# A change to a kernel

A Trainium2 kernel in raw Bass. Each change is traced through the code before it is run; then its result is given, and at the end why.

## The inputs

From the reference program:

~~~python
D_MODEL = 1024
BATCH = 1
SEQ = 256
DEPTH = 2
HY_WIDTH = D_MODEL // 4
HY_GROUPS = 4
ATT_WIDTH = D_MODEL // 2
ATT_HEADS = 4
ATT_HEAD_DIM = ATT_WIDTH // (2 * ATT_HEADS)
POOL_WINDOWS = (2, 4, 8, 16)
POOL_WIDTH = D_MODEL - HY_WIDTH - ATT_WIDTH
POOL_GROUP = POOL_WIDTH // len(POOL_WINDOWS)
IN_WIDTH = 3 * HY_WIDTH + 3 * ATT_WIDTH + POOL_WIDTH
ROPE_THETA = 500000.0
ROPE_DIM = ATT_HEAD_DIM // 4
Q_BLOCK = 128
HY_EMB = 33
HY_BANDS = (HY_EMB - 1) // 2
HY_FILTER_HIDDEN = 64
HY_DECAY_TARGET = 1e-2
HY_FAST_DECAY = 0.3
HY_SLOW_DECAY = 1.5
HY_SHIFT = 0.0
N_GROUPS = 4
EXPERTS_PER_GROUP = 4
N_EXPERTS = N_GROUPS * EXPERTS_PER_GROUP
TOP_K_IN_GROUP = 2
D_EXPERT = 256
PLE_DIM = 256
LN_EPS = 1e-5
RMS_EPS = 1e-5
DN_ALPHA = (2 * DEPTH) ** 0.25
DN_BETA = (8 * DEPTH) ** -0.25
MEM_LEN = 256
N_MIXERS = 2
N_LAYERS_A = (DEPTH + 1) // 2
N_LAYERS_B = DEPTH // 2
MEM_HEADS = 4
MEM_HEAD_DIM = 128
MEM_W = MEM_HEADS * MEM_HEAD_DIM
CHUNK = 128
A_WIDTH = D_MODEL
def setup_inputs(seed=0):
    out = dict(first_inputs(seed))
    for name, value in second_inputs(seed + 1).items():
        if name != "x":
            out[name + "_2"] = value
    return out
def setup_inputs(seed=0):
    import zlib
    import numpy as np
    out = dict(_drawn_inputs(seed))
    spreads = {}
    factors = {'moe_bgf': 3.57,
     'ple_bg': 3.264,
     'mem_norm_g_2': 2.699,
     'mem_qn_g_2': 3.821,
     'mem_kn_g_2': 4.442,
     'b_q_norm_g_2': 5.398,
     'b_qn_g_2': 4.496,
     'b_kn_g_2': 5.039,
     'moe_b_expert_2': 5.022}
    for name, (base, spread) in spreads.items():
        noise = np.random.default_rng([zlib.crc32(name.encode()), seed]).standard_normal(out[name].shape)
        drawn = base * np.exp(spread * noise) if base else spread * noise
        out[name] = jnp.asarray(drawn.astype(out[name].dtype))
    for name, factor in factors.items():
        out[name] = (out[name] * factor).astype(out[name].dtype)
    return out
~~~

## The kernel

This version passes the check below. Parts that the changes do not touch are left out, as marked.

~~~python
from contextlib import ExitStack
import concourse.bass as bass
from concourse import mybir
F32 = mybir.dt.float32
F32R = mybir.dt.float32r
I32 = mybir.dt.int32
ALU = mybir.AluOpType
ACT = mybir.ActivationFunctionType
X_AXIS = mybir.AxisListType.X
P = 128
T = 256
TB = T // P
D = 1024
DC = D // P
DEPTH = 2
UNIT = 2048
# ... lines 17 to 31 left out
    def tick(self, key):
        self.n += self.step
        self.values[key] = self.n
        return self.sem, self.step
    def at(self, key):
        return self.sem, self.values.get(key, self.step)
# ... lines 38 to 40 left out
    def tick(self):
        return self.sem, 1
    def at(self, p, i=0):
        return self.sem, p * self.per + i + 1
class Stream:
# ... lines 46 to 51 left out
    def landed(self):
        return (self.unit // RING + 1) * 32
    def count(self, ahead):
        return self.unit + ahead
    def early(self, ahead):
        return self.unit + ahead <= 0
OWN = RING + 2 * PARTS + 1
FIRST_TOKENS, TOKENS, MORE_TOKENS, ROWS, MEMORY = OWN + 1, OWN + 2, OWN + 3, OWN + 4, OWN + 5
def last_dense(unit, slot):
    ring = RING if slot < RING else PARTS
    want = slot if slot < RING else (slot - RING) % PARTS
    return [n for n in range(unit - ring, unit) if n % ring == want][0]
class Ring:
    MAIN = 6
# ... lines 66 to 75 left out
        first = more + a[0:6] + [TOKENS, MORE_TOKENS] + a[6:n]
        self.units = first + (a + a)[n:n + 12] + self.fixed * (self.MAIN - 2)
    def landed(self, n):
        return 16 * self.units[0:n + 1].count(self.units[n])
# ... lines 80 to 83 left out
        slot = self.fixed[k]
# ... lines 85 to 93 left out
class PairRing:
    STEPS, FIRST, PAIR = 6, 3, 12
    def __init__(self, unit):
        raw = [(unit + i) % RING for i in range(4)]
        q = [(unit + i) % PARTS for i in (1, 2, 0)]
        r = raw + [a + i for i in q for a in (RING, RING + PARTS)]
        self.unit, self.main = unit, 4 + 6 * (self.STEPS - 1)
        self.units = [r[n % 10] for n in range(self.main)]
# ... lines 102 to 108 stand in the diff
    def base(self, p):
# ... lines 110 to 120 stand in the diff
        same = [i for i in range(k) if self.loop[i] == self.loop[k]]
        if same:
            return self.base(p) + (same[-1] + 1)
        return None
    def last_used(self, passes, slot):
        if slot in self.last:
            return self.base(passes) + (self.last.index(slot) + 1)
        return self.base(passes) + (self.last_in_pair(slot) + 1 - self.PAIR)
# ... lines 129 to 153 left out
def program(nc, A, seen):
    ctx = ExitStack()
    with ctx:
# ... lines 157 to 169 left out
        def sb(name, shape, at, dt=F32, base=[0]):
            names[0] += 1
            return nc.alloc_sbuf_tensor_at(f"{name}_at{names[0]}", shape, dt, offset=at)
# ... lines 173 to 187 left out
        EX = sb("experts", [P, ROWS + 1, UNIT], 16512)
        X = sb("x", [P, TB, D], region(8192))
# ... lines 190 to 235 left out
        RW, RB = small.take("rw", [P, DC, 36]), small.take("route_b", [72, 1])
        GC = small.take("gain_cols", [P, 24])
        at = [0]
# ... lines 239 to 242 left out
        IDENT, LOWER, ONES, IOTA, UPPER1, CMASK = (const(P) for _ in range(6))
# ... lines 244 to 311 left out
        NE, SC, ST_ = 32, 32, 4
        HP, LP = (z.take(n, [P, TB, D], F32R) for n in ("tok_hi2", "tok_lo2"))
        XS1, XS2 = sb("xs1", [P, DC, T], th_at), sb("xs2", [P, DC, 512], th_at + 8192)
# ... lines 315 to 321 stand in the diff
        STS = [z.take(f"sel_t{i}", [P, T], F32R) for i in range(2)]
        TS = sb("products", [P, 512], z.at)
# ... lines 324 to 343 left out
        HF, LF = (z.take(n, [P, TB, D], F32R) for n in ("tok_hi1", "tok_lo1"))
        XF1, XF2 = sb("xs1_f", [P, DC, T], th_at), sb("xs2_f", [P, DC, 512], th_at + 8192)
# ... lines 346 to 349 left out
        early = Space(z_at, 6144)
# ... lines 351 to 354 left out
        SILF, GLUF, ATF = z.take("silu1", [P, 256]), z.take("glu1", [P, 256]), z.take("act_t1", [P, 2, P])
# ... lines 356 to 364 left out
        CUMF = [z.take(f"sums1_{i}", [P, 16 + NF]) for i in range(2)]
        K2F, KLF = z.take("keys1", [P, 2, TB]), z.take("keys_left1", [P, 2, TB])
        GTF, OTHERF = z.take("gate1", [P, 1]), z.take("other_group1", [P, TB, 4])
        wf_ = [z.take(f"wf{i}", [P, TB]) for i in range(8)]
        q1f, q2f = (z.take(n, [P, TB, 4]) for n in ("qa1", "qb1"))
        TABFF, TABL = z.take("tabf1", [P, 24]), z.take("tab1", [P, 24], I32)
        TDF = z.take("done_before1", [P, 8, NF])
        H1_BANKS, N1_BANKS = (2, 3, 4, 5), (6, 7, 4, 5)
        GATHER, MEM_BANKS = (6, 7, 4, 5, 0, 1, 2, 3), (6, 7, 6, 7)
        BK = [ctx.enter_context(nc.psum_tensor(f"bank{i}", [P, 512], F32)) for i in range(8)]
# ... lines 375 to 386 left out
        small_ready = signal("small_ready")
# ... lines 388 to 390 left out
        dve_ready = signal("dve_ready")
        act_ready, pool_ready = signal("act_ready"), signal("pool_ready")
        gathered = signal("gathered")
        class SlotSignals:
            def __init__(self, L):
                def ps(n, per=1):
                    return PassSignal(sem(f"s{L}_{n}"), per)
                self.land = [sem(f"s{L}_land{i}") for i in range({2: ROWS + 1, 3: MEMORY + 1}.get(L, 5))]
# ... lines 399 to 412 left out
        EPG = [4, 4, 8, 8]
        GW, GAIN, H_AT = [8, 8, 10, 10], [None, None, 8, 16], [0, 0, 0, 4]
        FIRST_WIDTH = [UNIT, UNIT, 4 * 320, 8]
# ... lines 416 to 422 stand in the diff
                m.ring = PairRing(s.unit) if L < DEPTH else Ring(s.unit, [ROWS] if L == 2 else [MEMORY, ROWS])
            assert m.ring.unit == s.unit, (L, m.ring.unit, s.unit)
            return m, m.ring
        NR = [20, 20, 36, 36]
        MOE_W = [(A["moe_w1"][0], A["moe_w3"][0], A["moe_w2"][0]), (A["moe_w1"][1], A["moe_w3"][1], A["moe_w2"][1]),
# ... lines 428 to 431 left out
        def _(sp):
            s = Stream()
            after_experts = {}
            def load(dst_src):
                if s.slot() in after_experts:
                    sp.wait_ge(*after_experts.pop(s.slot()))
                elif not s.early(1 - RING):
                    sp.wait_ge(split_half[1], s.count(1 - RING))
                for dst, src in dst_src:
                    sp.dma_start(dst, src).then_inc(raw_in[s.slot()], 16)
# ... lines 442 to 482 left out
                        load_unit(A["b_w_out_2"][0], (r, r + 256), 4, n0, 512)
            def load_pairs(L):
# ... lines 485 to 497 stand in the diff
                        slot, before = ring.units[n], ring.before(n)
                        if before is not None:
                            sp.wait_ge(m.used, before + 1)
                        elif slot < RING:
                            sp.wait_ge(split_half[1], s.count(last_dense(s.unit, slot) + 1 - s.unit))
                        else:
                            sp.wait_ge(unit_used, s.count(last_dense(s.unit, slot) + 1 - s.unit))
# ... lines 505 to 509 left out
                sp.wait_ge(*dve_ready.at(("table", L)))
                passes = sp.value_load(TABL[0:1, 0:1], min_val=4, max_val=6)
# ... lines 512 to 514 left out
                with sp.Fori(ring.FIRST, passes) as p:
                    ids = [expert(p * 4 + (i - 11)) for i in range(6)]
                    for k in range(ring.PAIR):
                        slot, before = ring.loop[k], ring.loop_before(p, k)
                        sp.wait_ge(m.used, ring.base(p) + (ring.last_in_pair(slot) + 1 - ring.PAIR) if before is None else before)
# ... lines 520 to 526 left out
                for i, slot in enumerate(ring.last):
                    sp.wait_ge(m.used, ring.base(end) + (ring.last_in_pair(slot) + 1 - ring.PAIR))
# ... lines 529 to 531 left out
            def load_slots(L):
                w1, w3, w2 = MOE_W[L]
                m, ring = ring_of(L, s)
                per, G = ring.per, ST_
                def up(slot, e, half):
                    src = (w1, w3)[half][bass.ds(e, 1), :, :].rearrange("a (p j) n -> p (a j n)", j=DC)
                    sp.dma_start(place(slot)[:, :], src).then_inc(m.land[slot], 16)
                def down(slot, e):
                    src = w2[bass.ds(e, 1), :, :].rearrange("a (p j) n -> p (a j n)", j=2)
                    sp.dma_start(place(slot)[:, :], src).then_inc(m.land[slot], 16)
# ... lines 542 to 546 left out
                for n in range(ring.MAIN * per):
                    slot, before = ring.units[n], ring.before(n)
                    if before is not None:
                        sp.wait_ge(m.used, before + 1)
                    elif slot == OWN:
                        sp.wait_ge(*(dve_ready.at(("moe_out", 1)) if L == 2 else pturned.at((("mla", 3), 3))))
                    elif slot == ROWS:
                        sp.wait_ge(*(dve_ready.at("aln") if L == 2 else turned.at((("heads_b", 3), 1))))
                    elif slot == MEMORY:
                        sp.wait_ge(*turned.at((("heads_m", 3), 1)))
                    elif slot == FIRST_TOKENS:
                        sp.wait_ge(m.used, per + 2 * G)
                    elif slot in (TOKENS, MORE_TOKENS):
                        sp.wait_ge(unit_used, s.count(0))
# ... lines 561 to 577 left out
            for tb in range(TB):
                sp.dma_start(X[:, tb, :], A["x"][0, tb * P:(tb + 1) * P, :]).then_inc(*x_in[tb].tick("x"))
            for slot, n in enumerate(("ln0_g", "ln0_b")):
                sp.dma_start(ROW[0:1, slot, :], A[n].rearrange("(a n) -> a n", a=1)).then_inc(*first_rows.tick("ln0"))
# ... lines 582 to 588 left out
            for half in range(2):
                a = slice(512 * half, 512 * half + 512)
                for tb in range(TB):
                    sp.wait_ge(*dve_ready.at(("out", half, tb)))
                    sp.dma_start(A["out"][0, tb * P:(tb + 1) * P, a], X[:, tb, a]).then_inc(*out_done.tick((half, tb)))
            sp.wait_ge(*out_done.at((1, TB - 1)))
        @block.gpsimd
        def _(pool):
            ch = Chain(pool, chain_sem["pool"])
            def row(src, slot, a=0):
                n = src.shape[-1]
                pool.dma_start(ROW[:, slot, a:a + n], src.partition_broadcast(P)).then_inc(*rows_in.tick(None))
# ... lines 601 to 606 left out
            def param(kind, key, dst, src):
                pool.dma_start(dst, src).then_inc(*params_in[kind].tick(key))
            pool.dma_start(CS[:, :], A["c_small"]).then_inc(*consts_in.tick("consts"))
            def hyena_params(L):
# ... lines 611 to 633 left out
                param("late", L, BAND[:, :, :, :], A["c_band"])
                param("late", L, INV[:, :, :], A["c_inv"])
                ch.do(pool.memset(PW[:, :, :], 0.0))
                for g in range(4):
                    a = slice(64 * (g % 2), 64 * (g % 2) + 64)
                    param("late", L, PW[a, g // 2, a], A["pool_w"][L][g])
            def route_params(L, name_w, name_b, i):
# ... lines 641 to 647 stand in the diff
                if L >= DEPTH:
                    return
                if L:
                    pool.wait_ge(*act_ready.at(("logits", L - 1)))
# ... lines 652 to 659 left out
            def low_tokens(L, high, low):
                for half in range(2):
# ... lines 662 to 672 stand in the diff
                pool.wait_ge(*scores_ready.at((("att", L), 3)))
                for tb in range(TB):
# ... lines 675 to 678 left out
                low_tokens(L, HF, LF)
                if L == DEPTH - 1:
# ... lines 681 to 698 left out
                if L == DEPTH - 1:
                    pool.wait_ge(*gathered.at((L, 15)))
# ... lines 701 to 766 left out
        def _(pe):
# ... lines 768 to 792 left out
            def unit_by_token(banks, chunk, first, last, w=512, mid=None, src=(TH, TL)):
                hi, lo = src
# ... lines 795 to 839 left out
            def pair_experts(L):
                N, C, G = NR[L], 64, 2
# ... lines 842 to 846 left out
                pe.wait_ge(*dve_ready.at(("rw", L)))
                claim(6, 7)
                for c in range(DC):
                    pe.matmul(BK[6][0:2 * N, 0:T], RWF[:, c, 0:2 * N], TH[:, c, :], start=c == 0, stop=False,
                              skip_group_check=True)
                    ins = pe.matmul(BK[6][0:N, 0:T], RWF[:, c, 0:N], TL[:, c, :], start=False, stop=c == DC - 1,
                                    skip_group_check=True)
                ins.then_inc(*small_ready.tick(("logits", L)))
                def turn_logits():
                    pe.wait_ge(*act_ready.at(("logits", L)))
# ... lines 857 to 859 left out
                    ins.then_inc(*small_ready.tick(("logits_t", L)))
# ... lines 861 to 881 left out
                def first_gather(chunks):
                    for c in chunks:
                        b = GATHER[c]
                        claim(b)
                        gather(BK[b][:, 0:T], c, SELF[:, :, 0:T]).then_inc(*gathered.tick((L, c)))
# ... lines 887 to 895 left out
                def second_gather():
                    pe.wait_ge(*dve_ready.at(("sel2", L)))
                    for c in range(DC):
                        b = (2, 3, 0, 1)[c % 4]
# ... lines 900 to 913 stand in the diff
                    for f in range(2):
                        ins = pe.transpose(BK[bank][:, f * P:(f + 1) * P], GLUF[:, f * P:(f + 1) * P], IDENT)
                    ins.then_inc(*m.at.tick())
                def down(q, slots):
# ... lines 918 to 928 left out
                def scatter_half(half, st, first=False):
                    for tb in range(TB):
                        for y in (YHF, YLF):
                            ins = pe.matmul(BK[2 * tb + half][:, :], st[:, tb * P:(tb + 1) * P],
                                            y[:, half * 512:half * 512 + 512], start=first and y is YHF, stop=False,
                                            skip_group_check=True)
# ... lines 935 to 944 left out
                def landed(n):
                    pe.wait_ge(m.land[ring.pair[ring.units[n]]], ring.landed(n))
                n = 0
                for q in range(ring.STEPS):
                    x, off = (XF1, P * q) if q < 2 else (XF2, P * (q - 2))
                    bank = 6 + q % 2
                    if q == 0:
                        for c in range(4):
                            pe.wait_ge(*xs_at(L, c))
                    if q == 2:
# ... lines 955 to 965 stand in the diff
                    if q >= 1:
                        turn_glu(q - 1, 13 - bank)
                    if q >= 2:
                        scatter(q - 2, STF[q % 2], q == 2)
                    landed(n + 2)
                    up(1, bank, x, off, ring.units[n + 2:n + 4])
# ... lines 972 to 978 left out
                passes = pe.value_load(TABL[0:1, 0:1], min_val=4, max_val=6)
                more = pe.value_load(TABL[0:1, 20:21], min_val=1, max_val=3)
                with pe.Fori(ring.FIRST, passes) as p:
                    a, b, prev, q = p * 2, p * 2 + 1, p * 2 - 1, p - ring.FIRST
                    def ready(k):
                        pe.wait_ge(m.land[ring.pair[ring.loop[k]]], ring.loop_landed(p, k))
                        return ring.loop[k:k + 2]
# ... lines 986 to 995 left out
                    down(prev, ready(0))
                    pe.wait_ge(*m.xs_dve.at(q, 0))
                    gather_two(6, 4)
# ... lines 999 to 1006 stand in the diff
                    up(1, 7, XF1, P, ready(8))
                    down(a, ready(10))
                last = pe.snap(more * 2 + 5)
                turn_glu(last, 7)
                scatter(more * 2 + 4, STF[0])
                mem = L == DEPTH - 1
# ... lines 1013 to 1015 left out
                pe.wait_ge(m.land[ring.pair[ring.last[0]]], ring.last_landed(end))
# ... lines 1017 to 1020 left out
                for half in range(2):
                    pe.wait_ge(*m.yl.at(last, half))
# ... lines 1023 to 1027 left out
            def turn_half(L, half):
                for g in (2 * half, 2 * half + 1):
                    turn(("h1", L), X, DC, [dve_ready.at(("mixed", L, half))], low=g % 2 == 1, groups=(g,), banks=(4, 5, 4, 5))
            def slot_experts(L):
                m, ring = ring_of(L, s)
                N, C, G, per = NR[L], SC, ST_, ring.per
                pe.wait_ge(*params_in["route"].at(L))
                claim(6, 7)
# ... lines 1036 to 1043 stand in the diff
                    for _ in range(n):
                        pe.matmul(BK[bank][:, :], IDENT, CS[:, 0:512], start=True, stop=True)
                logits(0)
# ... lines 1047 to 1057 stand in the diff
                R, lower, ones = BK[6], COUNT2[:, 0:P], COUNT2[:, P:2 * P]
                both = MSEL[:, :, :].rearrange("p b n -> p (b n)")
                pe.matmul(R[:, 0:2 * NE], lower, both, start=True, stop=False, skip_group_check=True)
                pe.matmul(R[:, NE:2 * NE], ones, MSEL[:, 0, :], start=False, stop=True, skip_group_check=True)
                pe.matmul(R[:, 2 * NE:3 * NE], ones, MSEL[:, 0, :], start=False, stop=False, skip_group_check=True)
                pe.matmul(R[:, 2 * NE:3 * NE], ones, MSEL[:, 1, :], start=False, stop=True, skip_group_check=True)\
# ... lines 1064 to 1071 left out
                def first_gather(chunks):
                    for c in chunks:
                        b = GATHER[c]
                        claim(b)
                        gather(BK[b][:, 0:T], c, SEL[:, :, 0:T]).then_inc(*gathered.tick((L, c)))
# ... lines 1077 to 1091 left out
                def second_gather():
                    pe.wait_ge(*dve_ready.at(("sel2", L)))
                    for c in range(DC):
                        b = (2, 3, 0, 1)[c % 4]
                        claim(b)
                        gather(BK[b][:, :], c, SEL).then_inc(*gathered.tick((L, 8 + c)))
                        owner[b] = xs_at(L, 8 + c)
                def up(half, bank, x, off, slots, chunks=range(DC), first=True, last=True):
                    out = BK[bank][:, 256 * half:256 * half + 256]
                    for n, j in enumerate(chunks):
                        for t in range(G):
                            w = place(slots[t])[:, :].rearrange("p (j n) -> p j n", j=DC)[:, j, :]
                            ins = pe.matmul(out[C * t:C * t + C], x[:, j, off + C * t:off + C * t + C], w,
                                            start=first and n == 0, stop=last and n == len(chunks) - 1, skip_group_check=True)
                            if last and n == len(chunks) - 1:
                                ins.then_inc(m.used, 1)
# ... lines 1108 to 1124 left out
                def scatter_half(half, st, first=False):
                    for tb in range(TB):
                        for y in (YH2, YL2):
                            ins = pe.matmul(BK[2 * tb + half][:, :], st[:, tb * P:(tb + 1) * P],
                                            y[:, half * 512:half * 512 + 512], start=first and y is YH2, stop=False,
                                            skip_group_check=True)
# ... lines 1131 to 1136 left out
                for p in range(ring.MAIN):
                    units = ring.units[p * per:p * per + per]
                    x, off = (XS1, P * p) if p < 2 else (XS2, P * (p - 2))
                    bank = 6 + p % 2
                    def landed(k0):
                        for k in range(k0, k0 + G):
# ... lines 1143 to 1158 stand in the diff
                        up(0, bank, x, off, units[0:G])
                        claim(0, 1, 2, 3)
                        scatter(p - 1, STS[p % 2], p == 1)
                    landed(G)
                    up(1, bank, x, off, units[G:2 * G])
# ... lines 1164 to 1172 left out
                with pe.Fori(ring.MAIN, steps) as p:
                    def landed(k0):
                        for k in range(k0, k0 + G):
                            pe.wait_ge(m.land[ring.fixed[k]], ring.loop_landed(p, k))
                    pe.wait_ge(*m.sel.at(p - ring.MAIN))
                    for half, ready in ((0, m.gather_a), (1, m.gather_b)):
                        for c in range(4):
                            ins = gather(BK[6 + half][:, c * P:c * P + P], 4 * half + c, SELL)
                        ins.then_inc(*ready.tick())
# ... lines 1182 to 1193 left out
                last = pe.snap(more + (ring.MAIN - 1))
                for half in range(2):
                    pe.wait_ge(*m.yl.at(last, half))
# ... lines 1197 to 1208 left out
            for L in range(DEPTH):
# ... lines 1210 to 1330 left out
                for j in range(2):
                    for kb, (a, w) in enumerate(((0, P + 8), (P - 8, P + 8))):
                        for i in range(2):
                            g = 2 * j + i
                            ins = pe.matmul(BK[3][64 * i:64 * i + 64, j * T + a:j * T + a + w], UPL[:, kb, 64 * g:64 * g + 64],
                                            BAND[:, kb, g, a:a + w], start=j == 0 and kb == 0, stop=j == 1 and kb == 1,
                                            skip_group_check=True)
# ... lines 1338 to 1565 left out
            def scores(r):
# ... lines 1567 to 1569 left out
                for qb, at0, w, i, bank in cells:
                    q_ = slice(qb * P, qb * P + P)
                    pe.matmul(BK[bank][:, at0:at0 + w], QTN[:, 2 * r + i, q_], KTN[:, 2 * r + i, 0:w], start=qb == 1, stop=False,
                              skip_group_check=True)
                for qb, at0, w, i, bank in cells:
                    q_, part = slice(qb * P, qb * P + P), slice(64 * i, 64 * i + 64)
                    ins = pe.matmul(BK[bank][:, at0:at0 + w], QTR[part, r, q_], KTR[part, r, 0:w], start=False, stop=qb == 0,
                                    skip_group_check=True)
# ... lines 1578 to 1590 left out
            def values(r):
# ... lines 1592 to 1595 left out
                for i in range(2):
                    v_ = slice(256 * (2 * r + i) + P, 256 * (2 * r + i) + 256)
                    pe.matmul(BK[a][:, i * T:i * T + T], KV[:, 0, v_], at_[:, i, 0:2 * P], start=True, stop=False,
                              skip_group_check=True)
                    ins = pe.matmul(BK[a][:, i * T + P:i * T + T], KV[:, 1, v_], at_[:, i, 2 * P:3 * P], start=False, stop=True,
                                    skip_group_check=True)
# ... lines 1602 to 1633 left out
        def _(act):
# ... lines 1635 to 1637 left out
            def split(width=UNIT):
                act.wait_ge(raw_in[s.slot()], s.landed())
                if s.part() in after_experts:
                    act.wait_ge(*after_experts.pop(s.part()))
                if not s.early(1 - PARTS):
                    act.wait_ge(unit_used, s.count(1 - PARTS))
# ... lines 1644 to 1663 left out
            def used(first, j):
                act.wait_ge(unit_used, s.count(first + j + 1 - s.unit))
# ... lines 1666 to 1668 left out
            def pair_experts(L):
                N, G = NR[L], 2
                split()
                turn(("h1", L), DC, TH, banks=H1_BANKS, groups=(2, 3))
# ... lines 1673 to 1680 stand in the diff
                   .then_inc(*act_ready.tick(("logits", L)))
                split()
# ... lines 1683 to 1694 left out
                def tokens(dst, bank, n):
                    act.wait_ge(*gathered.at((L, n)))
                    act.activation(dst, bank, ACT.Copy).then_inc(*xs_even.tick((L, n)))
# ... lines 1698 to 1704 left out
                def silu(bank, used):
                    act.wait_ge(m.used, used)
                    act.activation(SILF[:, :], BK[bank][:, 0:256], ACT.Silu).then_inc(*m.silu.tick())
# ... lines 1708 to 1735 left out
                passes = act.value_load(TABL[0:1, 0:1], min_val=4, max_val=6)
# ... lines 1737 to 1751 left out
                last, end = act.snap(more * 2 + 5), act.snap(more + ring.FIRST)
# ... lines 1753 to 1766 left out
            def slot_experts(L):
                m, ring = ring_of(L, s)
                N, G, per = NR[L], ST_, ring.per
                act.activation(RT[:, 0:1], ZERO, ACT.Sqrt)
                for half in range(2):
                    g = 2 * half
                    act.wait_ge(*turned.at((("h1", L), g)))
                    for i, c in enumerate((2 * g, 2 * g + 1)):
                        ins = act.activation(XT[:, c, :], BK[4][:, i * T:i * T + T], ACT.Copy,
                                             scale=GC[:, GAIN[L] + c:GAIN[L] + c + 1])
                    ins.then_inc(*turn_hi.tick((("h1", L), g)))
                    act.wait_ge(*dve_ready.at(("mixed", L, half)))
                    a = slice(512 * half, 512 * half + 512)
# ... lines 1780 to 1787 stand in the diff
                act.wait_ge(*dve_ready.at(("diff2", L)))
                act.activation(w_[1][:, :], w_[0][:, :], ACT.Exp).then_inc(*act_ready.tick(("exp2", L)))
                act.wait_ge(*params_in["bias"].at(L))
# ... lines 1791 to 1797 stand in the diff
                act.activation(WROW[:, :], BK[1][:, :], ACT.Copy)
                act.activation(RROW[:, :], BK[7][:, 0:T], ACT.Copy).then_inc(*rows_ready.tick(L))
                def silu(p, bank):
                    act.wait_ge(*m.gs.at(p))
                    act.wait_ge(m.used, p * per + 2 * G)
# ... lines 1803 to 1839 left out
            for L in range(DEPTH):
# ... lines 1841 to 1847 left out
                def take(dst, bank, key):
                    act.wait_ge(unit_used, s.count(0))
# ... lines 1850 to 2179 left out
        def _(dve):
# ... lines 2181 to 2216 left out
            def route_low(L):
                N = NR[L]
# ... lines 2219 to 2321 left out
            def pair_experts(L):
                N, E, C, G = NR[L], EPG[L], 64, 2
# ... lines 2324 to 2416 left out
                def tokens(dst, bank, n):
                    dve.wait_ge(*gathered.at((L, n)))
                    dve.tensor_copy(dst, bank).then_inc(*xs_odd.tick((L, n)))
# ... lines 2420 to 2428 left out
                for i in range(4):
                    src, dst = CUMF[i % 2], CUMF[(i + 1) % 2]
# ... lines 2431 to 2469 left out
                def gate(c):
                    c.do(dve.tensor_scalar(EQF[:, :], KROWF[:, :], JP[:, 0:1], None, ALU.is_equal))
                    c.go(dve.tensor_scalar(JP[:, 0:1], JP[:, 0:1], 128.0, None, ALU.add))
                    c.do(dve.tensor_tensor_reduce(TSF[:, :], EQF[:, :], WROWF[:, :], 1.0, 0.0, ALU.mult, ALU.add, GTF[:, 0:1]))
                def places(c, st):
# ... lines 2475 to 2481 stand in the diff
                        dve.wait_ge(*m.yh.at(q, half))
                        a = slice(half * 512, half * 512 + 512)
                        dve.tensor_tensor(YLF[:, a], BK[4 + half][:, :], YHF[:, a].bitcast(F32), ALU.subtract)\
# ... lines 2485 to 2514 left out
                passes = dve.value_load(TABL[0:1, 0:1], min_val=4, max_val=6)
# ... lines 2516 to 2537 left out
                last, end = dve.snap(more * 2 + 5), dve.snap(more + ring.FIRST)
                for q in range(PARTS):
                    after_experts[q] = (m.used, ring.last_used(end, RING + PARTS + q))
                def low_memory(g):
                    dve.wait_ge(*turn_hi.at(("mem", g)))
                    dve.tensor_tensor(XL3[:, 2 * g:2 * g + 2, 0:T], BK[MEM_BANKS[g]][:, :].rearrange("p (c t) -> p c t", c=2),
                                      XH3[:, 2 * g:2 * g + 2, 0:T].bitcast(F32), ALU.subtract).then_inc(*turn_lo.tick(("mem", g)))
# ... lines 2545 to 2571 left out
            def slot_experts(L):
                m, ring = ring_of(L, s)
                N, E, C, G, per = NR[L], EPG[L], SC, ST_, ring.per
# ... lines 2575 to 2637 left out
                def tokens(dst, bank, c, n):
                    dve.wait_ge(*gathered.at((L, n)))
                    dve.tensor_scalar(dst, bank, GCX[:, c:c + 1], None, ALU.mult).then_inc(*xs_odd.tick((L, n)))
                dve.wait_ge(*act_ready.at(("exp2", L)))
                do(dve.tensor_scalar(W[5], W[1], 1.0, None, ALU.add))
# ... lines 2643 to 2653 stand in the diff
                    do(dve.tensor_tensor(dst[:, 16:16 + NE], src[:, 16:16 + NE], src[:, 16 - (1 << i):16 - (1 << i) + NE], ALU.add))
                sums = CUM[1][:, 16:16 + NE]
                do(dve.tensor_tensor(OVB[:, :], sums, XC[:, :], ALU.subtract))
                do(dve.tensor_scalar(OVB[:, :], OVB[:, :], float(C), 1024.0 - C, ALU.mult, ALU.add))
                do(dve.tensor_tensor(OVB[:, :], OVB[:, :], CE[:, :], ALU.subtract))
# ... lines 2659 to 2662 left out
                for i in range(4):
                    go(dve.tensor_scalar(DG2[:, i, :], IDENT, K2S[:, i // 2, i % 2:i % 2 + 1], None, ALU.mult))
                    go(dve.tensor_scalar(DG2[:, 4 + i, :], IDENT, w_[5 + i // 2][:, i % 2:i % 2 + 1], None, ALU.mult))
# ... lines 2666 to 2674 stand in the diff
                go(dve.tensor_scalar(KLS[:, :, :], KLS[:, :, :], -512.0, None, ALU.add))
                def select(c):
# ... lines 2677 to 2781 left out
            for L in range(DEPTH):
# ... lines 2783 to 2881 left out
                def low(key, i, a):
# ... lines 2883 to 3297 left out
def constants():
# ... lines 3299 to 3312 left out
    for g, win in enumerate((2, 4, 8, 16)):
        lo, hi = np.clip(pos - win // 2, 0, T - 1), np.clip(pos + win // 2 - 1, 0, T - 1)
# ... lines 3315 to 3322 left out
    ds, dc2 = ds0.copy(), dc[:, 0:P].copy()
# ... lines 3324 to 3358 left out
~~~

## The check

Each version is built for the chip and then run in the instruction-level simulator with its race detector on. The run must end, and the outputs must be finite and agree with the reference within bounds. A version can fail by a data race, a semaphore race, a deadlock, NaN or inf, wrong values, a read of memory that it has not written, or a refusal by the build. The simulator fills memory that was never written with NaN and refuses most reads of bytes that still belong to an earlier tile. The race detector takes semaphore waits and drains, with what follows from them, as order. Queue order serves between TensorE's matmuls and transposes, except in the row-tile case below; on another engine it does not order a compute instruction's write after an earlier compute instruction's read, whatever the distance. It also counts as data races, when nothing orders them, two engines on one PSUM bank and 32-partition quadrant, reads included; two matmuls from different row tiles of one tiling mode into one bank and quadrant; and two Pool instructions in which different Q7 cores both read or both write the same 16 partitions, the cores being counted from each operand's start partition. A wait on an engine's compute instruction covers its earlier compute instructions. Most reads of SBUF or PSUM bytes last written under another tensor's name are refused, padding included.

## Change 1, to the kernel above

~~~diff
--- before.py
+++ after.py
@@ -102,7 +102,7 @@
         self.loop, self.last = r[4:10] + r[4:6] + r[0:4], r[4:6]
         self.pair = {slot: i // 2 for i, slot in enumerate(r)}
     def landed(self, n):
-        return 64 * self.units[0:n + 1].count(self.units[n])
+        return 32 * self.units[0:n + 1].count(self.units[n])
     def before(self, n):
         same = [i for i in range(n) if self.units[i] == self.units[n]]
         return same[-1] if same else None
@@ -110,11 +110,11 @@
         return p * self.PAIR + (self.main - self.FIRST * self.PAIR)
     def loop_landed(self, p, k):
         slot = self.loop[k]
-        n = 64 * (self.units.count(slot) + self.loop[0:k + 1].count(slot))
-        return (p - self.FIRST) * (64 * self.loop.count(slot)) + n
+        n = 32 * (self.units.count(slot) + self.loop[0:k + 1].count(slot))
+        return (p - self.FIRST) * (32 * self.loop.count(slot)) + n
     def last_landed(self, passes):
         slot = self.last[0]
-        return (passes - self.FIRST) * (64 * self.loop.count(slot)) + 64 * (self.units.count(slot) + 1)
+        return (passes - self.FIRST) * (32 * self.loop.count(slot)) + 32 * (self.units.count(slot) + 1)
     def last_in_pair(self, slot):
         return [i for i in range(self.PAIR) if self.loop[i] == slot][-1]
     def loop_before(self, p, k):
@@ -315,7 +315,6 @@
         XSL = z.take("xs_loop", [P, DC, P])
         DG2, XT = sb("diag2", [P, 10, P], z.at), sb("x_t", [P, DC, T], z.at)
         YH2, YL2 = (z.take(n, [P, D], F32R) for n in ("ys_hi2", "ys_lo2"))
-        LGT2 = sb("logits_t2", [72, T], z.at)
         SEL, SELL = z.take("sel2", [P, TB, 512], F32R), z.take("sel_loop", [P, TB, P], F32R)
         KROW, WROW, RROW = z.take("key_rows", [P, 512]), z.take("weight_rows", [P, 512]), z.take("root_row", [P, T])
         EQ, TDONE = z.take("equal", [P, 512]), z.take("done_before", [P, 16, NE])
@@ -416,7 +415,7 @@
         slot_signals = {L: SlotSignals(L) for L in range(4)}
         xs_even, xs_odd, rows_ready = signal("xs_even"), signal("xs_odd"), signal("rows_ready")
         def xs_at(L, c):
-            return (xs_odd if c % 2 else xs_even).at((L, c))
+            return (xs_odd if c % 2 and (L < DEPTH or c >= DC) else xs_even).at((L, c))
         def ring_of(L, s):
             m = slot_signals[L]
             if m.ring is None:
@@ -485,13 +484,11 @@
                 w1, w3, w2 = MOE_W[L]
                 m, ring = ring_of(L, s)
                 def up(slot, e, half):
-                    for i, w in enumerate((w1, w3)):
-                        src = w[bass.ds(e, 1), 512 * half:512 * half + 512, :].rearrange("a (p j) n -> p (a j n)", j=4)
-                        sp.dma_start(EX[:, slot, 1024 * i:1024 * i + 1024], src).then_inc(m.land[ring.pair[slot]], 16)
+                    src = (w1, w3)[half][bass.ds(e, 1), :, :].rearrange("a (p j) n -> p (a j n)", j=DC)
+                    sp.dma_start(EX[:, slot, :], src).then_inc(m.land[ring.pair[slot]], 16)
                 def down(slot, e):
-                    for i in range(2):
-                        src = w2[bass.ds(e, 1), P * i:P * i + P, :].rearrange("a p n -> p (a n)")
-                        sp.dma_start(EX[:, slot, 1024 * i:1024 * i + 1024], src).then_inc(m.land[ring.pair[slot]], 16)
+                    src = w2[bass.ds(e, 1), :, :].rearrange("a (p j) n -> p (a j n)", j=2)
+                    sp.dma_start(EX[:, slot, :], src).then_inc(m.land[ring.pair[slot]], 16)
                 n = 0
                 for step in range(ring.STEPS):
                     for k in range(4 if step == 0 else 6):
@@ -641,7 +638,7 @@
                 wg, we = A[name_w[0]][i], A[name_w[1]][i]
                 n = we.shape[-1]
                 if L:
-                    pool.wait_ge(*(dve_ready.at(("rw", L - 1)) if L <= DEPTH else small_ready.at(("logits", L - 1))))
+                    pool.wait_ge(*(dve_ready.at(("rw", L - 1)) if L <= DEPTH else small_ready.at(("logits_t", L - 1))))
                 for c in range(DC):
                     param("route", L, RW[:, c, 0:4], wg[c * P:(c + 1) * P, :])
                     param("route", L, RW[:, c, 4:4 + n], we[c * P:(c + 1) * P, :])
@@ -662,11 +659,9 @@
                     a, q = slice(512 * half, 512 * half + 512), slice(64 * half, 64 * half + 64)
                     by_stride = "p b (q j) -> p b j q"
                     by_run = "p b (j q) -> p b j q"
-                    j = 4 if L < DEPTH else DC
-                    hi, lo = (t[:, :, a].rearrange(by_run, j=j) if L < DEPTH else t[:, :, :].rearrange(by_run, j=j)[:, :, :, q]
-                              for t in (high, low))
                     pool.wait_ge(*act_ready.at(("hh", L, half)))
-                    pool.tensor_tensor(lo, X[:, :, a].rearrange(by_stride, j=j), hi.bitcast(F32), ALU.subtract)\
+                    pool.tensor_tensor(low[:, :, :].rearrange(by_run, j=DC)[:, :, :, q], X[:, :, a].rearrange(by_stride, j=DC),
+                                       high[:, :, :].bitcast(F32).rearrange(by_run, j=DC)[:, :, :, q], ALU.subtract)\
                         .then_inc(*pool_ready.tick(("hl", L, half)))
             for L in range(DEPTH):
                 hyena_params(L)
@@ -900,14 +895,14 @@
                         claim(b)
                         gather(BK[b][:, :], c, SELF).then_inc(*gathered.tick((L, 8 + c)))
                         owner[b] = xs_at(L, 8 + c)
-                def up(half, bank, x, off, slots):
-                    out = BK[bank][:, :].rearrange("p (m n) -> p m n", m=2)
-                    for j in range(4):
+                def up(half, bank, x, off, slots, chunks=range(DC), first=True, last=True):
+                    out = BK[bank][:, 256 * half:256 * half + 256]
+                    for n, j in enumerate(chunks):
                         for t in range(G):
-                            w = EX[:, slots[t], :].rearrange("p (m j n) -> p m j n", m=2, j=4)[:, :, j, :]
-                            ins = pe.matmul(out[C * t:C * t + C], x[:, 4 * half + j, off + C * t:off + C * t + C], w,
-                                            start=half == 0 and j == 0, stop=half == 1 and j == 3, skip_group_check=True)
-                            if j == 3:
+                            w = EX[:, slots[t], :].rearrange("p (j n) -> p j n", j=DC)[:, j, :]
+                            ins = pe.matmul(out[C * t:C * t + C], x[:, j, off + C * t:off + C * t + C], w,
+                                            start=first and n == 0, stop=last and n == len(chunks) - 1, skip_group_check=True)
+                            if last and n == len(chunks) - 1:
                                 ins.then_inc(m.used, 1)
                 def turn_glu(q, bank):
                     pe.wait_ge(*m.glu.at(q))
@@ -955,11 +950,12 @@
                         claim(0, 1, 2, 3)
                     claim(bank)
                     landed(n)
-                    up(0, bank, x, off, ring.units[n:n + 2])
+                    up(0, bank, x, off, ring.units[n:n + 2], range(4) if q == 0 else range(DC), last=q > 0)
                     if q == 0:
                         first_gather(range(5, 8))
                         for c in range(4, 8):
                             pe.wait_ge(*xs_at(L, c))
+                        up(0, bank, x, off, ring.units[n:n + 2], range(4, DC), first=False)
                     if q == 1:
                         rows()
                         second_gather()
@@ -999,8 +995,10 @@
                     gather_two(7, 6)
                     scatter(prev, STF[1])
                     pe.wait_ge(*m.xs_act.at(q, 1))
-                    up(0, 6, XF1, 0, ready(2))
+                    gate_units = ready(2)
+                    up(0, 6, XF1, 0, gate_units, range(6), last=False)
                     pe.wait_ge(*m.xs_dve.at(q, 1))
+                    up(0, 6, XF1, 0, gate_units, range(6, DC), first=False)
                     up(1, 6, XF1, 0, ready(4))
                     up(0, 7, XF1, P, ready(6))
                     turn_glu(a, 6)
@@ -1036,8 +1034,9 @@
                 def logits(g):
                     for c in (2 * g, 2 * g + 1):
                         pe.wait_ge(*(turn_lo if g % 2 else turn_hi).at((("h1", L), g)))
-                        ins = pe.matmul(BK[6][0:N, 0:T], RW[:, c, 0:N], XT[:, c, :], start=c == 0, stop=c == DC - 1,
-                                        skip_group_check=True)
+                        for tb in range(TB):
+                            ins = pe.matmul(BK[7][:, tb * P:tb * P + N], XT[:, c, tb * P:tb * P + P], RW[:, c, 0:N],
+                                            start=c == 0 and tb == 0, stop=c == DC - 1, skip_group_check=True)
                     return ins
                 def keep_running(bank, n):
                     claim(bank)
@@ -1047,11 +1046,7 @@
                 logits(1)
                 turn_half(L, 1)
                 logits(2)
-                logits(3).then_inc(*small_ready.tick(("logits", L)))
-                pe.wait_ge(*act_ready.at(("logits", L)))
-                for tb in range(TB):
-                    ins = pe.transpose(BK[7][:, tb * P:tb * P + N], LGT2[0:N, tb * P:tb * P + P], IDENT[0:N, 0:N])
-                ins.then_inc(*small_ready.tick(("logits_t", L)))
+                logits(3).then_inc(*small_ready.tick(("logits_t", L)))
                 keep_running(4, 2)
                 pe.wait_ge(*act_ready.at(("rwh", L)))
                 pe.wait_ge(*dve_ready.at(("onehot", L)))
@@ -1143,16 +1138,12 @@
                             pe.wait_ge(m.land[units[k]], ring.landed(p * per + k))
                     if p == 0:
                         first_gather(range(5, 8))
-                        early, late = (0, 2, 4, 6, 1, 3), (5, 7)
                         claim(bank)
-                        for c in early:
+                        landed(0)
+                        for c in range(DC):
                             pe.wait_ge(*xs_at(L, c))
-                        landed(0)
-                        up(0, bank, x, off, units[0:G], early, last=False)
+                            up(0, bank, x, off, units[0:G], (c,), first=c == 0, last=c == DC - 1)
                         rows()
-                        for c in late:
-                            pe.wait_ge(*xs_at(L, c))
-                        up(0, bank, x, off, units[0:G], late, first=False)
                     else:
                         claim(bank)
                         landed(0)
@@ -1673,8 +1664,8 @@
                 act.wait_ge(*dve_ready.at(("ln1", L)))
                 for half in range(2):
                     a = slice(512 * half, 512 * half + 512)
-                    act.activation(HF[:, :, a].rearrange("p b (j q) -> p b j q", j=4),
-                                   X[:, :, a].rearrange("p b (q j) -> p b j q", j=4), ACT.Copy)\
+                    act.activation(HF[:, :, :].rearrange("p b (j q) -> p b j q", j=DC)[:, :, :, 64 * half:64 * half + 64],
+                                   X[:, :, a].rearrange("p b (q j) -> p b j q", j=DC), ACT.Copy)\
                        .then_inc(*act_ready.tick(("hh", L, half)))
                 act.wait_ge(*small_ready.at(("logits", L)))
                 act.activation(LGTF[0:2 * N, :], BK[6][0:2 * N, 0:T], ACT.Identity, bias=RB[0:2 * N, 0:1])\
@@ -1780,8 +1771,6 @@
                     act.activation(HP[:, :, :].rearrange("p b (j q) -> p b j q", j=DC)[:, :, :, 64 * half:64 * half + 64],
                                    X[:, :, a].rearrange("p b (q j) -> p b j q", j=DC), ACT.Copy)\
                        .then_inc(*act_ready.tick(("hh", L, half)))
-                act.wait_ge(*small_ready.at(("logits", L)))
-                act.activation(LGT2[0:N, :], BK[6][0:N, 0:T], ACT.Copy).then_inc(*act_ready.tick(("logits", L)))
                 root(("n2", L), 2)
                 act.wait_ge(*dve_ready.at(("diffs", L)))
                 act.activation(q1[:, :, 0:4], q2[:, :, 0:4], ACT.Exp).then_inc(*act_ready.tick(("exp4", L)))
@@ -1791,7 +1780,7 @@
                 def tokens(dst, bank, c, n):
                     act.wait_ge(*gathered.at((L, n)))
                     act.activation(dst, bank, ACT.Copy, scale=GCX[:, c:c + 1]).then_inc(*xs_even.tick((L, n)))
-                for c in range(0, DC, 2):
+                for c in range(DC):
                     tokens(XS1[:, c, :], BK[GATHER[c]][:, 0:T], c, c)
                 act.wait_ge(*small_ready.at(("rows", L)))
                 act.activation(KROW[:, :], BK[0][:, :], ACT.Copy)
@@ -2475,7 +2464,9 @@
                     c.do(dve.tensor_tensor(st[:, :], EQF[:, 0:T], EQF[:, T:2 * T], ALU.add))
                 def glu(q, bank):
                     dve.wait_ge(*m.silu.at(q))
-                    dve.scalar_tensor_tensor(GLUF[:, :], SILF[:, :], GTF[:, 0:1], BK[bank][:, 256:512], ALU.mult, ALU.mult)\
+                    dve.scalar_tensor_tensor(GLUF[:, :].rearrange("p (i q) -> p q i", i=2),
+                                             SILF[:, :].rearrange("p (q i) -> p q i", i=2), GTF[:, 0:1],
+                                             BK[bank][:, 256:512].rearrange("p (q i) -> p q i", i=2), ALU.mult, ALU.mult)\
                        .then_inc(*m.glu.tick())
                 def low_y(q):
                     for half in range(2):
@@ -2643,11 +2634,9 @@
                 do(dve.reciprocal(W[5], W[5]))
                 do(dve.tensor_tensor(W[5], W[5], W[4], ALU.mult))
                 do(dve.tensor_tensor(W[6], W[5], W[1], ALU.mult))
-                tokens(XS1[:, 1, :], BK[GATHER[1]][:, 0:T], 1, 1)
                 do(dve.tensor_scalar(XC[:, :], TOT[:, :], 1.0 / C, -0.5 - 0.5 / C, ALU.mult, ALU.add))
                 do(dve.tensor_scalar(XC[:, :], XC[:, :], ROUND, None, ALU.add))
                 do(dve.tensor_scalar(XC[:, :], XC[:, :], -ROUND, 0.0, ALU.add, ALU.max))
-                tokens(XS1[:, 3, :], BK[GATHER[3]][:, 0:T], 3, 3)
                 do(dve.tensor_copy(CUM[0][:, 16:16 + NE], XC[:, :]))
                 for i in range(5):
                     src, dst = CUM[i % 2], CUM[(i + 1) % 2]
@@ -2666,9 +2655,8 @@
                 for i in range(2):
                     go(dve.tensor_scalar(DG2[:, 8 + i, :], IDENT, RS[:, i:i + 1], None, ALU.mult))
                 done(("diag", L))
-                tokens(XS1[:, 5, :], BK[GATHER[5]][:, 0:T], 5, 5)
-                tokens(XS1[:, 7, :], BK[GATHER[7]][:, 0:T], 7, 7)
                 do(dve.tensor_scalar(KLS[:, :, :], K2S[:, :, :], -256.0, None, ALU.add))
+                dve.wait_ge(*gathered.at((L, DC - 1)))
                 for tb in range(TB):
                     pick(ch, tb, KLS, slice(0, 512), RAMP[:, :])
                 done(("sel2", L))
~~~

### Trace

1. The hunks in order.
 - PairRing `landed`, `loop_landed`, `last_landed`: 64 becomes 32.
 - `LGT2` removed.
 - `xs_at`: for L >= 2 and c < 8 always `xs_even`.
 - `load_pairs` `up`/`down`: one DMA per slot, new row order.
 - Pool route wait: key `logits_t`.
 - `low_tokens`: one layout, j=8.
 - Pair `up`: one matrix per call, columns 256*half.
 - Pair step 0: gate split into chunks 0-3 and 4-7.
 - Pair loop: gate split 0-5 and 6-7.
 - Slot `logits`: straight into BK[7], token-major; the transpose and ACT copy go.
 - Slot p == 0: chunks one by one, then `rows()`.
 - ACT `HF`: j=8 layout.
 - ACT tokens: all eight chunks.
 - Pair `glu`: de-interleaving write.
 - DVE: four `tokens` removed, one `gathered` wait added.

2. Landing counts. Each of `up` and `down` issues one DMA of +16, and two slots share `m.land[ring.pair[slot]]`. A pair therefore adds 32. First use waits 32, second 64. In the loop, a slot occurring `loop.count` times adds 32 per occurrence; at p=3 the first use waits 32*(units.count+1), and at p=4 32*loop.count more. Could a later DMA fill an early count? The reload waits on `m.used`, and PE only uses the pair after its full 32. Closed.

3. Slot bytes. w1[e] is 1024x256: with j=8 each partition gets 8*256 = 2048 floats, a full slot. w2[e] is 256x1024: 2*1024 = 2048. Nothing in a slot is left unwritten.

4. Does the contraction match? Partition p, chunk j of w1 is row 8p+j. `HF` gets, at j*128+64*half+q, X[512*half+8q+j]. For half=1, q=3, j=2 that is column 323, feature 538; its partition is 67 and 8*67+2 = 538. `low_tokens` uses the same map, shape [128,2,8,64] on all three operands. The printed pair `tokens` copies apply no per-chunk gain, so the permutation harms nothing there.

5. Does down match? w2 partition p, piece i is row 2p+i. `glu` writes column i*128+q from SILF[2q+i] and BK[2q+i]; `turn_glu` turns f*128 pieces, so piece f partition q is feature 2q+f. The operands are [128,128,2] and only one input is in PSUM, as the Trainium skill's PSUM page requires.

6. Pair `up` in PSUM. half=0 fills columns 0:256 with w1, half=1 fills 256:512 with w3, which is where silu and glu read. The second call starts again in the same bank. PSUM (Trainium skill): a start clears bits, not data. The gate group is complete by then, so its values stay. At q=0 the continuation has first=False and only PE work on other banks lies between. With G=2, each t owns its own two quadrants.

7. `m.used`: the q=0 first call has last=False, so 0 increments; the second gives 2. Every complete matrix still gives 2, in the same ring order. Could silu read columns 0:256 while `up(1)` writes the bank? Its threshold is unchanged, and the old product was complete only after both calls, so it already covers the second call.

8. Operand readiness, pair. q=0 waits chunks 0-3, then 4-7, before using each; `up(1)` follows. At q=2, `claim(0, 1, 2, 3)` meets owners `xs_at(L, 12..15)`, and each queue's earlier copies are covered. In the loop, `up(0, 6, ...)` writes bank 6 straight after `m.xs_act.at(q, 1)`. That bank held chunks 4 and 5 from `gather_two(6, 4)`, so that wait is the evacuation of 4 and 5. Chunks 6 and 7 wait for `m.xs_dve.at(q, 1)`. Rewrites of XF1 follow later gathers, which cover earlier PE reads.

9. Could a pair gather read HF/LF chunks 0-3 with only half 0 stored? Each chunk now mixes both halves. The wait stands in lines 935 to 944, left out; nothing printed shows a half-only wait.

10. Slot logits. Output [128 tokens, 36] at columns 0:36 and 128:164 of BK[7], the transposes' old place. c=0, tb=0 starts and clears the bank; c=0, tb=1 finds clear bits and overwrites; later chunks add. `claim(6, 7)` frees bank 7, and the turns between use 4 and 5. The old ACT copy had no bias, so nothing is lost. Pool's reload of RW for L=3 waits `("logits_t", 2)`, the last reader.

11. The removed `act_ready.at(("logits", L))` wait also covered HP. Is HP still ordered before the gather? Pool's LP write waits on `("hh", L, half)`, and the gather reads LP as well as HP. Ordering LP therefore orders HP; the LP wait line itself is left out. XT's bytes go to DG2 only after logits. The later start in BK[6] no longer has an ACT reader to race.

12. Slot tokens. ACT copies c=0..7, each after `gathered.at((L, n))`, ticking `xs_even`; `xs_at` names the same signal for all eight. Odd copies 8+ stay on `xs_odd`. PE at p=0 issues gathers 5-7 and claims bank 6, then waits chunk by chunk. ACT needs DVE only up to exp2, DVE reaches diag without gathers, and `rows()` comes after: no cycle. `up` with `(c,)` starts at c=0 only and gives 4 increments at c=7.

13. DVE's removed token 7 wait guarded SEL against overwriting under the first gather. The new `dve.wait_ge(*gathered.at((L, DC - 1)))` stands before `pick` and restores it. The other three gathered waits protected no printed write: XC, CUM and DG2 are not read by the gathers. ACT reads odd columns of GCX now; the lines that fill it are left out. XS1 overlays TH, whose earlier PE readers the gather ticks cover.

14. Weighed: layouts, counts and flags agree. The riskiest new access is the pair gather over chunks that mix halves, whose deciding wait is unseen; for the SEL overwrite the added `gathered` wait closes it. A pass is expected, with a data race as the main alternative.

Verdict before the run: it passes the check (chance of passing: 83 in 100).

### Result

The version passed the check.

## Why change 1 passed

A near version failed with a data race:

~~~text
RaceCondition: Single-core race (core 0)
WRITE(sel2_at132_180) without proper synchronization with prior op READ(sel2_at132_180) which is PE instruction #3132, but this WRITE is only synchronized with PE instructions through #3100.
Prior Instruction I-6069 :  PE Matmult out=[dt.float32@bank3_set:[[512, 128], [1, 256]]] in=[dt.float32r@sel2_at132_180_set:[[1024, 128], [1, 256]], dt.float32r@tok_lo2_at124_172_set+896:[[2048, 128], [1, 128]]] start_tensor_calc=False stop_tensor_calc=False tile_size=(128, 128) tile_position=(0, 0) 
[cut]
~~~

From that version to this one:

~~~diff
--- before.py
+++ after.py
@@ -2657,4 +2657,5 @@
                 done(("diag", L))
                 do(dve.tensor_scalar(KLS[:, :, :], K2S[:, :, :], -256.0, None, ALU.add))
+                dve.wait_ge(*gathered.at((L, DC - 1)))
                 for tb in range(TB):
                     pick(ch, tb, KLS, slice(0, 512), RAMP[:, :])
~~~

The easiest place to break is the rewrite of `SEL` on the Vector engine. PE's `first_gather` reads `SEL[:, :, 0:T]` for eight chunks, and `pick(ch, tb, KLS, slice(0, 512), RAMP[:, :])` then writes columns 0:512 of the same tensor for the second gather.

In the passing kernel before the change, `tokens(XS1[:, 7, :], ...)` stood on the Vector engine before that `pick`, and its `dve.wait_ge(*gathered.at((L, n)))` with n = 7 ordered the write after the last read. Change 1 moves the four odd first copies to ACT, which already had the four even ones, so that order leaves the Vector engine. The added `dve.wait_ge(*gathered.at((L, DC - 1)))` brings it back: DC - 1 = 7, and a wait on an engine's compute instruction covers its earlier compute instructions.

The near version lacks only that line. Its message names the write of `sel2_at132_180` and the PE read, #3132, synchronised only through #3100. The read uses `tok_lo2` at +896 = 7 * 128, with output in bank 3 = `GATHER[7]`, so it is chunk 7 of the first gather. The message does not print the writing instruction; it is likely the first `pick`.

The deciding rule, from the check's statement and the message, is that a write needs a semaphore path after another engine's read. The Trainium skill's overview likewise calls unsynchronised access by independent engines a real hazard.

On a chip. No chip run of this version is shown, and a pass in the simulator leaves that open.

The trace in hindsight. The forecast was right. Step 13 decided it: it saw that the removed token 7 wait guarded `SEL` and that the new wait stands before `pick`.

Some steps rest on left-out lines. Step 9 has the wait before the pair gather, step 11 the wait for LP, step 13 the fill of `GCX` and the overlay of XS1 on TH. Step 8 takes the bodies of `gather_two` and of the loop copies as given, and step 12 takes the Vector path to diag.

The pass settles, for the simulator, that none of these raced or gave values outside the bounds. Step 14 ranked the unseen pair wait as riskiest; the near run shows that the `SEL` rewrite was a real risk too.

To carry over. When copies out of PSUM move from one engine to another, list what each removed wait also protected on the old engine, above all a later rewrite of an operand that the matmuls read, and find the wait that now orders that rewrite after the last matmul.
